# A change to a kernel

A Trainium2 kernel in raw Bass. Each change is traced through the code before it is run; then its result is given, and at the end why.

## The inputs

From the reference program:

~~~python
D_MODEL = 1024
BATCH = 1
SEQ = 256
DEPTH = 2
CTX_LEN = 256
GRID_W = 64
MLA_HEADS = 8
QK_NOPE_DIM = 64
QK_ROPE_DIM = 32
QK_HEAD_DIM = QK_NOPE_DIM + QK_ROPE_DIM
V_HEAD_DIM = 64
Q_LORA_RANK = 256
KV_LORA_RANK = 128
MLA_OUT = MLA_HEADS * V_HEAD_DIM
CONV_DIM = 512
CONV_K = 3
IN_SPLITS = [Q_LORA_RANK,
             Q_LORA_RANK + KV_LORA_RANK,
             Q_LORA_RANK + KV_LORA_RANK + QK_ROPE_DIM,
             Q_LORA_RANK + KV_LORA_RANK + QK_ROPE_DIM + CONV_DIM,
             Q_LORA_RANK + KV_LORA_RANK + QK_ROPE_DIM + 2 * CONV_DIM]
D_IN = Q_LORA_RANK + KV_LORA_RANK + QK_ROPE_DIM + 3 * CONV_DIM
KV_COL_START = Q_LORA_RANK
KV_COL_END = Q_LORA_RANK + KV_LORA_RANK + QK_ROPE_DIM
MIX_WIDTH = MLA_OUT + CONV_DIM
D_FF = 2816
N_MOD = 9
ROPE_BASE = 10000.0
EPS = 1e-6
Q_BLOCK = 128
ATTN_SCALE = 1.0 / math.sqrt(QK_HEAD_DIM)
DEPTH_2 = 1
D_MIX = D_MODEL
ML_HEADS = 4
ML_HEAD_DIM = 128
ML_WIDTH = ML_HEADS * ML_HEAD_DIM
HG_HEADS = 4
CONV_W = 3
def setup_inputs(seed=0):
    out = dict(first_inputs(seed))
    for name, value in second_inputs(seed + 1).items():
        if name != "x":
            out[name + "_2"] = value
    return out
def setup_inputs(seed=0):
    import zlib
    import numpy as np
    out = dict(_drawn_inputs(seed))
    spreads = {}
    factors = {'ctx': 3.245,
     'b_ada': 3.037,
     'q_norm_w': 8.0,
     'kv_norm_w': 8.0,
     'norm1_w_2': 2.976,
     'mlstm_norm_w_2': 14.704,
     'hgrn_lb_logits_2': 8.0,
     'hgrn_norm_w_2': 3.113,
     'norm2_w_2': 6.541}
    for name, (base, spread) in spreads.items():
        noise = np.random.default_rng([zlib.crc32(name.encode()), seed]).standard_normal(out[name].shape)
        drawn = base * np.exp(spread * noise) if base else spread * noise
        out[name] = __import__('jax').numpy.asarray(drawn.astype(out[name].dtype))
    for name, factor in factors.items():
        out[name] = (out[name] * factor).astype(out[name].dtype)
    return out
~~~

## The kernel

This version passes the check below. Parts that the changes do not touch are left out, as marked.

~~~python
from contextlib import ExitStack
import numpy as np
import concourse.bass as bass
from concourse import mybir
F32 = mybir.dt.float32
F32R = mybir.dt.float32r
U32 = mybir.dt.uint32
ACT = mybir.ActivationFunctionType
ALU = mybir.AluOpType
AX_X = mybir.AxisListType.X
P = 128
D = 1024
# ... lines 13 to 41 left out
PARAMS, N_PARAMS = _columns(
# ... lines 43 to 45 left out
    + [("final1", KC), ("c1", 2 * KC), ("b_mod", N_MOD_2 * KC), ("norm_a", KC), ("norm_b", KC),
       ("gate_b", 1), ("qk_conv", 9 * KC), ("ml_norm", MH), ("lb", 2 * 2 * MH), ("hg_norm", MH),
       ("ffn_conv", 9 * 2 * FC), ("final2", KC)])
LEVELS = 7
EARLY_CONSTS = 3 * P + 32 + 2 * LAT + 1
CONSTS, N_CONSTS = _columns(
    [("ident", P), ("ones", P), ("sum_rows", 32), ("perm", P), ("cos", LAT), ("sin", LAT), ("eps", 1),
     ("level", (LEVELS + 1) * P), ("causal", 2 * P)])
# ... lines 54 to 111 left out
HEAD_STEPS = [("rope", 0), ("rope", 1)] + [(what, j) for j in range(HEADS // 2) for what in ("key", "query")]
HEAD_STEPS += [("value", c) for c in range(T // P)]
ROPE_ROWS = P // ROPE
def head_moves(steps, ctx_queries):
    return sum({"rope": ROPE_ROWS * ctx_queries, "key": 0, "query": 2, "value": 1}[what] for what, _ in HEAD_STEPS[:steps])
PROJECTIONS = {
# ... lines 118 to 120 left out
def build_program(nc, stream, sides_in, columns_in, cond_in, x_in, ctx2_in, params_in, consts_in, out, until=None):
    with ExitStack() as stack:
# ... lines 123 to 155 left out
        def sem(name):
            if name not in sems:
                sems[name] = stack.enter_context(nc.semaphore(name))
            return sems[name]
# ... lines 160 to 281 left out
        q_ml = arena[:, 6:8, :].rearrange("p a (b t) -> p (a b) t", b=2)
        k_ml, v_hg = arena[:, 8:12, :], arena[:, 16:20, :]
# ... lines 284 to 304 left out
        for level in range(2, LEVELS):
            at, n = T - (2 * P * MH >> level - 1), 2 * P * MH >> level
# ... lines 307 to 322 left out
        HALVES_B = [(name, c) for name in PROJECTIONS if name != "hg_g" for c in range(4)]
        GATE_UNITS = len(HALVES_B) // 2
        HALVES_BEFORE_UP = DEPTH * (2 * (2 * UP + 8 * len(GROUPS)) + 16 + 8) + 1 + len(HALVES_B) + 8
        gate_h = column_slots.rearrange("p s (k t) -> p (s k) t", t=LAT)
        DECAY_STEPS = (16, 17, 18, 19)
        V_HALVES = [n for n, (name, _) in enumerate(HALVES_B) if name.endswith("_v")]
# ... lines 329 to 405 left out
        def _(pe):
# ... lines 407 to 688 left out
            def mla_and_conv(i):
# ... lines 690 to 733 left out
                for n, (what, j) in enumerate(HEAD_STEPS):
# ... lines 735 to 743 left out
                    if what == "value":
# ... lines 745 to 751 left out
                    elif what == "key":
                        last = nc.tensor.matmul(acc[:, :], w_k[:, j * P:(j + 1) * P], latent[:, 2, :], start=True, stop=True)
                    else:
                        block_ = j if what == "query" else HEADS // 2 + j
# ... lines 756 to 806 left out
            def projections():
# ... lines 808 to 824 left out
                for n, (name, c) in enumerate(HALVES_B):
# ... lines 826 to 836 left out
            def hgrn():
                pe.wait_ge(sem("projected"), len(HALVES_B))
# ... lines 839 to 899 left out
            def mlstm():
                pe.wait_ge(sem("late_consts"), 16)
                pe.wait_ge(sem("gate_rows"), 1)
# ... lines 903 to 914 left out
                pe.wait_ge(sem("conv_silu"), 3)
# ... lines 916 to 921 left out
                def scores(hd):
                    if hd:
                        pe.wait_ge(sem("ml_weighted"), 2 * hd)
                    for c in range(4):
                        last = nc.tensor.matmul(bank[c // 2][:, c % 2 * LAT:(c % 2 + 1) * LAT], k_ml[:, hd, c * P:(c + 1) * P],
                                                q_ml[:, hd, :], start=c % 2 == 0, stop=c % 2 == 1, skip_group_check=True)
# ... lines 928 to 995 left out
        def _(act):
# ... lines 997 to 1012 left out
            def cond_silu(b):
                act.wait_ge(loaded, 16 + 16 * (b + 1))
                nc.scalar.activation(late[:, 0:2 * D], late[:, 0:2 * D], ACT.Silu).then_inc(sem("cond_rows"), 1)
# ... lines 1016 to 1149 left out
            def swiglu(name, norm_name, norm_after):
                f, t0 = FFNS.index(name), START[norm_name]
                def silu(p, j):
                    act.wait_ge(sem("pair_ready"), p + (UP * f + 1))
                    nc.scalar.activation(squares[:, j, t0:], bank[PAIR_BANKS[j][0]][:, 0:T - t0], ACT.Silu).then_inc(sem("silu_ready"), 1)
                def delayed_silu(p=0):
                    act.wait_ge(sem("gate_scaled"), sum(raw_units(other) for other in DELAYED_FFN[:DELAYED_FFN.index(norm_name)]) + p + 1)
                    act.wait_ge(sem("bias_moved"), DELAYED.index(norm_name) + 1)
                    for which, a, b in halves(norm_name):
                        last = nc.scalar.activation(squares[:, p, a:b], squares[:, p, a:b], ACT.Silu, bias=delayed_bias[p][0][which])
# ... lines 1160 to 1171 left out
                for p in range(1, UP):
# ... lines 1173 to 1183 left out
                    else:
                        silu(p - 1, (p - 1) % PAIRS)
# ... lines 1186 to 1191 left out
                down(name, norm_after, lambda: silu(*last), lambda: high(*last), then=THEN.get(norm_after))
# ... lines 1193 to 1218 left out
            def mla_and_conv(i):
# ... lines 1220 to 1240 left out
                for n, (what, j) in enumerate(HEAD_STEPS):
                    if what == "key":
# ... lines 1243 to 1245 left out
                    if what == "rope":
                        act.wait_ge(sem("roped"), 11 * i + 2 + j)
                        for k in range(ROPE_ROWS if t0 == 0 else 0):
                            nc.scalar.activation(q_heads[NOPE:QK, ROPE_ROWS * j + k, 0:CTX], acc[ROPE * k:ROPE * (k + 1), 0:CTX],
                                                 ACT.Copy, scale=SCALE).then_inc(sem(f"query_moved{tag}"), 1)
                    elif what == "query":
                        for s in range(2):
                            nc.scalar.activation(q_heads[0:NOPE, 2 * j + s, t0:], acc[NOPE * s:NOPE * (s + 1), 0:T - t0],
                                                 ACT.Copy, scale=SCALE).then_inc(sem(f"query_moved{tag}"), 1)
                    else:
                        nc.scalar.activation(values[:, j, :], acc[:, :], ACT.Copy).then_inc(sem(f"query_moved{tag}"), 1)
                convert(AT[f"out{i}", 0], 0)
                if i == DEPTH - 1 and until is None:
                    act.wait_ge(sem("h_ready"), h_before(f"norm2{i}") + KC)
                    act.dma_start(x[:, :, 0:CTX], ctx2_in).then_inc(sem("ctx2_loaded"), 16)
                units = attention_units(t0)
                for n in range(len(units) + 2):
                    if n in CONV_STEPS[i]:
                        c = CONV_STEPS[i].index(n)
                        act.wait_ge(sem("conv_gated"), 4 * i + c + 1)
                        nc.scalar.activation(h_hi[:, 4 + c, t0:], squares[:, c, t0:], ACT.Copy).then_inc(sem("conv_high"), 1)
                    if n < len(units):
                        keys = units[n][2]
                        act.wait_ge(sem("negmax"), seen(i) + n + 1)
                        if n >= 3:
                            act.wait_ge(sem("prob_turned"), seen(i) + n - 2)
                        if n >= 4:
                            act.wait_ge(sem("sums_inverted"), seen(i) // 2 + (n - 4) // 2 + 1)
                        nc.scalar.activation(probs[:, n % 3, 0:keys], bank[SCORE_BANKS[n % 3]][:, 0:keys], ACT.Exp,
                                             bias=small[:, n % 4:n % 4 + 1],
                                             accum_out=small[:, 8 + n % 4:9 + n % 4]).then_inc(sem("exp"), 1)
                    m = n - 2
                    if m >= 0:
                        keys = units[m][2]
                        act.wait_ge(sem("prob_turned"), seen(i) + m + 1)
                        if m >= 4:
                            act.wait_ge(sem("attend_sum"), seen(i) // 2 + (m - 4) // 2 + 1)
                        nc.scalar.activation(probs_turned[:, m % 4, 0:keys], bank[6 + m % 2][:, 0:keys], ACT.Copy)\
                            .then_inc(sem("prob_turned_moved"), 1)
                out_product(f"out{i}", f"norm3{i}", AT[f"up2{i}", 0])
            def gate_rows():
                act.wait_ge(sem("gate_abs"), 1)
                own.link(nc.scalar.activation(gate_tmp[0], gate_tmp[0], ACT.Exp, scale=-1.0))
                nc.scalar.activation(gate_tmp[0], gate_tmp[0], ACT.Ln, bias=const("ones", 0, 1)).then_inc(sem("gate_log"), 1)
            def move(n):
                name, c = HALVES_B[n]
                act.wait_ge(sem("projection_sum"), n + 1)
                acc = bank[n % 4]
                if name == "ml_q":
                    last = nc.scalar.activation(q_raw[:, c, :], acc[:, 0:LAT], ACT.Copy)
                elif name == "ml_k":
                    last = nc.scalar.activation(k_raw[:, c, :], acc[:, :], ACT.Copy)
                elif name in ("hg_zf", "hg_zb"):
                    d = int(name == "hg_zb")
                    own.mark(nc.scalar.activation(decay[d][:, c, :], acc[:, :], ACT.Sigmoid))
                    last = nc.scalar.activation(k_hg[d][:, c, :], acc[:, :], ACT.Sigmoid, scale=-1.0)
                elif name == "hg_q":
                    last = nc.scalar.activation(q_hg[:, c, :], acc[:, 0:LAT], ACT.Silu)
                elif name.endswith("_v"):
                    m = V_HALVES.index(n)
                    if m >= 2:
                        act.wait_ge(sem("value_turned"), m - 1)
                    last = nc.scalar.activation(squares[:, m % 2, :], acc[:, :], ACT.Copy)
                else:
                    last = nc.scalar.activation(o_gate[:, c, :], acc[:, 0:LAT], ACT.Sigmoid)
                last.then_inc(sem("projected"), 1)
            def projections():
                act.wait_ge(sem("bound_logits"), 1)
                for k in range(2):
                    own.link(nc.scalar.activation(bounds[:, k, :, :], small[:, 56:64].rearrange("p (d c) -> p d c", d=2), ACT.Sigmoid,
                                                  scale=-1.0 if k else 1.0))
                nc.scalar.activation(small[:, 33:34], bounds[:, 0, 0, 0:1], ACT.Copy).then_inc(sem("bounds"), 1)
                for n in range(len(HALVES_B) + 2):
                    if n + 1 < len(HALVES_B):
                        convert(AT["in", (n + 1) // 2], (n + 1) % 2)
                    if 1 <= n <= len(HALVES_B):
                        move(n - 1)
                    if n - 2 in V_HALVES:
                        m = V_HALVES.index(n - 2)
                        act.wait_ge(sem("value_turned"), m + 1)
                        target, scale = (v_ml[:, :, m, 0:P], 1.0) if m < 4 else (v_hg[:, :, m % 4 * P:(m % 4 + 1) * P], MSCALE)
                        nc.scalar.activation(target, bank[4][:, :].rearrange("p (c f) -> p c f", c=4), ACT.Copy, scale=scale)\
                            .then_inc(sem("value_moved"), 1)
                    if n == DECAY_STEPS[-1] + 1:
                        gate_rows()
                    if n in DECAY_STEPS:
                        own.wait(own.n)
                        d, pair = divmod(DECAY_STEPS.index(n), 2)
# ... lines 1334 to 1344 stand in the diff
            def hgrn():
                def blocks(a, size):
                    return a.rearrange("p h (n two b) -> p h n two b", two=2, b=size)
                for level in range(LEVELS + 1):
                    n, size = level + 1, 1 << level
                    if level == 0:
                        act.wait_ge(sem("projected"), len(HALVES_B))
                    if n > N_FACTORS:
                        act.wait_ge(sem("hg_product"), n - N_FACTORS + 1)
                    q, k = (blocks(f, size) for f in hg_factor[n % N_FACTORS])
                    for merged, sources, half_of, what in ((q, hg_queries, (1, 0), "query"), (k, hg_keys, (0, 1), "key")):
                        act.wait_ge(sem(f"hg_{what}_updated"), level + 1)
                        for d in range(2):
                            last = nc.scalar.activation(merged[:, :, :, half_of[d], :], blocks(sources[d], size)[:, :, :, half_of[d], :], ACT.Copy)
                            own.mark(last) if d == 0 else None
                        own.wait(own.n)
                        last.then_inc(sem(f"hg_{what}_merged"), 1)
# ... lines 1362 to 1367 stand in the diff
                    if hd >= 2:
                        act.wait_ge(sem("hg_out_sum"), hd - 1)
                    nc.scalar.activation(hg_ctx_scores[:, hd % 2, :], bank[hd][:, :], ACT.Copy).then_inc(sem("hg_ctx_moved"), 1)
                    if hd >= 2:
                        convert(AT["out", 0], hd - 2)
                nc.scalar.activation(small[:, 72:73], const("eps"), ACT.Sqrt)
                for hd in range(MH):
                    act.wait_ge(sem("hg_out_sum"), hd + 1)
                    for b in range(2):
                        own.mark(nc.scalar.activation(junk[2 * hd + b], bank[4 + hd][:, b * P:(b + 1) * P], ACT.Square,
                                                      accum_out=hg_sums[:, 2 * hd + b:2 * hd + b + 1]))
                own.wait(own.n)
                nc.scalar.activation(hg_sums, hg_sums, ACT.Sqrt, bias=const("eps"), scale=1.0 / P).then_inc(sem("hg_rms"), 1)
            def mlstm():
                act.wait_ge(sem("u_cols"), 1)
                nc.scalar.activation(small[:, 40:56], small[:, 40:56], ACT.Exp).then_inc(sem("ml_floor"), 1)
                def decays(n):
                    hd, d = n // 2, n % 2
                    act.wait_ge(sem("ml_masked"), n + 1)
                    open_chunk = (2, P, LAT) if d == 0 else (3, 0, P)
                    for c, a, b in ((0, 0, LAT), (1, 0, LAT), open_chunk):
                        u = u_cols[:, MH * (4 * d + c) + hd:MH * (4 * d + c) + hd + 1]
                        own.mark(nc.scalar.activation(ml_decay[d][:, c, a:b], bank[2 + d][:, a:b], ACT.Exp, bias=u, scale=-1.0))
                    for c in range(2):
                        block_ = ml_decay[d][:, 2 + c, c * P:(c + 1) * P]
                        last = nc.scalar.activation(block_, block_, ACT.Exp)
                        if c == 0:
                            own.mark(last)
                    own.wait(own.n)
                    last.then_inc(sem("ml_decayed"), 1)
                decays(0)
                decays(1)
                for n in range(2 * MH):
                    if n + 2 < 2 * MH:
                        decays(n + 2)
                    if n >= 1:
                        num_out(n - 1)
                    if 1 <= n < 1 + MH:
                        high("hg", n - 1)
                nc.scalar.activation(small[:, 72:73], const("eps"), ACT.Sqrt)
                num_out(2 * MH - 1)
                own.wait(own.n)
                nc.scalar.activation(ml_sums, ml_sums, ACT.Sqrt, bias=const("eps"), scale=1.0 / P).then_inc(sem("ml_rms"), 1)
                act.wait_ge(sem("ml_rinv"), 1)
                for hd in range(MH):
                    nc.scalar.activation(ml_rows[:, hd, 0, :], ml_rows[:, hd, 0, :], ACT.Copy, scale=ml_sums[:, 2 * hd:2 * hd + 1])\
                        .then_inc(sem("ml_scaled0"), 1)
                for hd in range(MH):
                    high("ml", hd)
                out_product("out", "norm_b", AT["up", 0])
            def num_out(n):
                hd, d = n // 2, n % 2
                if d == 0:
                    act.wait_ge(sem("ml_rec"), n + 1)
                    for b in range(2):
                        last = nc.scalar.activation(ml_rows[:, hd, b, :], bank[4][:, b * V1:b * V1 + P], ACT.Copy, scale=ml_rec[:, 0, b:b + 1])
                        if b == 0:
                            own.mark(last)
                    own.wait(own.n)
                    last.then_inc(sem("ml_moved0"), 1)
                else:
                    act.wait_ge(sem("ml_moved1"), hd + 1)
                    for b in range(2):
                        own.mark(nc.scalar.activation(junk[2 * hd + b], ml_rows[:, hd, b, :], ACT.Square,
                                                      accum_out=ml_sums[:, 2 * hd + b:2 * hd + b + 1]))
            def high(part, hd):
                act.wait_ge(sem(f"{part}_gated"), hd + 1)
                source, chunk = (hg_out, hd) if part == "hg" else (ml_out, MH + hd)
                nc.scalar.activation(h_hi[:, chunk, CTX:], source[:, hd, :], ACT.Copy).then_inc(sem("out_high"), 1)
            def conv_ffn():
                def move(p, j, first=False):
                    act.wait_ge(sem("up_sum"), p + 1)
                    if not first:
                        act.wait_ge(sem("product_b"), p + 1)
                    for part in range(2):
                        source = bank[PAIR_BANKS[j][part]][:, 0:LAT]
                        centre = param("ffn_conv", 4 * 2 * FC + part * FC + p, 1)
                        last = nc.scalar.activation(acc_b[j][part], source, ACT.Copy, scale=centre)
                    last.then_inc(sem("up_moved"), 1)
                def gate(p, j):
# ... lines 1448 to 1450 left out
                    nc.scalar.activation(gate_bank[p % 2], acc_b[j][0], ACT.Silu).then_inc(sem("gate_b"), 1)
# ... lines 1452 to 1470 left out
            nc.scalar.activation(cond[:, :, CENTRE:CENTRE + 2], param("c1").rearrange("p (k c) -> p k c", c=2), ACT.Silu)\
# ... lines 1472 to 1486 left out
        def _(dve):
# ... lines 1488 to 1793 left out
            def mla_and_conv(i):
# ... lines 1795 to 1854 left out
                for n, (what, j) in enumerate(HEAD_STEPS):
                    if what == "rope":
                        rope_products(j)
                    if what == "key":
# ... lines 1859 to 1900 left out
            def segments(a, backwards):
                v = a.rearrange("p (s t) -> p s t", s=2)
                return v[:, :, ::-1] if backwards else v
            def gate_rows(part):
                g, log_f, forward, backward = squares[:, 3, :], gate_tmp[0], gate_tmp[1], gate_tmp[2]
                sums = [forward[0:MH, :], backward[0:MH, :]]
                u_back = arena[0:MH, 43, :]
                maxima = [rms[0:MH, :], rinv[0:MH, :]]
                if part == 0:
                    dve.wait_ge(sem("qk_conv"), 8)
                    nc.vector.scalar_tensor_tensor(log_f, g, -1.0, g, ALU.mult, ALU.max).then_inc(sem("gate_abs"), 1)
                elif part == 1:
                    dve.wait_ge(sem("gate_log"), 1)
                    own.link(nc.vector.scalar_tensor_tensor(log_f, g, 0.0, log_f, ALU.min, ALU.subtract))
                elif part == 2:
                    own.mark(nc.vector.tensor_copy(sums[0], log_f[32:32 + MH, :]))
                    own.mark(nc.vector.tensor_copy(segments(sums[1], False), segments(log_f[96:96 + MH, :], True)))
                    own.link(nc.vector.tensor_copy(segments(u_back, False), segments(g[64:64 + MH, :], True)))
                elif part == 3:
                    for d in range(2):
                        own.link(nc.vector.tensor_tensor_scan(sums[d], sums[d], sums[d], 0.0, ALU.add, ALU.bypass))
                elif part == 4:
                    own.mark(nc.vector.tensor_tensor(u_rows[0], g[0:MH, :], sums[0], ALU.subtract))
                    own.link(nc.vector.tensor_tensor(u_back, u_back, sums[1], ALU.subtract))
                elif part == 5:
                    for d, u in enumerate((u_rows[0], u_back)):
                        own.link(nc.vector.tensor_tensor_scan(maxima[d], u, u, 0.0, ALU.max, ALU.bypass))
                elif part == 6:
                    for d in range(2):
                        own.link(nc.vector.scalar_tensor_tensor(sums[d][:, CTX:], maxima[d][:, CTX:], -1.0, sums[d][:, CTX:],
                                                                ALU.mult, ALU.subtract))
                else:
                    own.mark(nc.vector.tensor_copy(segments(u_rows[1], False), segments(u_back, True)))
                    for a, rows in ((maxima, m_rows), (sums, floor_rows)):
                        own.mark(nc.vector.tensor_copy(rows[0], a[0][:, CTX:]))
                        own.mark(nc.vector.tensor_copy(rows[1], a[1][:, CTX:][:, ::-1]))
                    own.wait(own.n)
                    nc.vector.memset(small[:, 39:40], 0.0).then_inc(sem("gate_rows"), 1)
            def qk_conv(group, c):
                dve.wait_ge(sem("projected"), 4 * group + c + 1)
                windows = [(q_raw[:, c, :], q_ml[:, c, :], ROWS, GRID)] if group == 0 else \
                    [(k_raw[:, c, CTX:], k_ml[:, c, CTX:], ROWS, GRID), (k_raw[:, c, 0:CTX], k_ml[:, c, 0:CTX], 1, CTX)]
                for source, target, rows, cols in windows:
                    source, target = (a.rearrange("p (r c) -> p r c", c=cols) for a in (source, target))
                    own.link(nc.vector.tensor_scalar(target, source, param("qk_conv", KC * 4 + 4 * group + c, 1), None, ALU.mult))
                    for tap, (ro, co), (ri, ci) in taps(rows, cols):
                        to = target[:, ro, co]
                        own.link(nc.vector.scalar_tensor_tensor(to, source[:, ri, ci], param("qk_conv", KC * tap + 4 * group + c, 1), to,
                                                                ALU.mult, ALU.add))
                dve.sem_inc(sem("qk_conv"), 1)
            def context_keys(d, c):
                dve.wait_ge(sem("bounds"), 1)
                dve.wait_ge(sem("projected"), 16)
                own.mark(nc.vector.tensor_scalar(k_hg[d][:, c, :], k_hg[d][:, c, :], bounds[:, 1, d, c:c + 1], None, ALU.mult))
                dve.wait_ge(sem("decays"), 4 * d + c + 1)
                part = decay[d][:, c, 1:CTX] if d == 0 else decay[d][:, c, 0:CTX - 1]
                run = part[:, ::-1] if d == 0 else part
                own.link(nc.vector.tensor_tensor_scan(run, run, run, 1.0, ALU.mult, ALU.bypass))
                keys = hg_ctx_keys[d][:, c, 0:CTX - 1] if d == 0 else hg_ctx_keys[d][:, c, 1:CTX]
                own.link(nc.vector.tensor_tensor(keys, keys, part, ALU.mult))
            def first_queries(d, c):
                dve.wait_ge(sem("projected"), 17 + c)
                own.wait(own.n)
                last = nc.vector.tensor_tensor(hg_queries[d][:, c, :], q_hg[:, c, :], decay[d][:, c, CTX:], ALU.mult)
                own.mark(last)
            def diagonal_keys(c):
                nc.vector.tensor_tensor(hg_diagonal[:, c, :], hg_keys[0][:, c, :], hg_keys[1][:, c, :], ALU.add).then_inc(sem("hg_diagonal"), 1)
            def first_totals(d):
                a = decay[d][:, :, CTX:].rearrange("p h (n two) -> p h n two", two=2)
                own.mark(nc.vector.tensor_tensor(hg_totals[0][:, d * MH * P:(d + 1) * MH * P].rearrange("p (h n) -> p h n", h=MH),
                                                 a[:, :, :, 0], a[:, :, :, 1], ALU.mult))
            def later_totals():
                for level in range(1, LEVELS):
                    parts = hg_totals[level - 1].rearrange("p (n two) -> p n two", two=2)
                    own.link(nc.vector.tensor_tensor(hg_totals[level], parts[:, :, 0], parts[:, :, 1], ALU.mult))
            def projections():
                own.link(nc.vector.memset(v_ml[:, :, :, P:V1], 1.0))
                dve.wait_ge(sem("gate_sum"), 1)
                own.link(nc.vector.tensor_scalar(squares[:, 3, :], bank[6][:, :], param("gate_b"), None, ALU.add))
                for n in range(len(HALVES_B) - 1):
# ... lines 1981 to 1988 stand in the diff
                        context_keys((n - 18) // 4, (n - 18) % 4)
                    if 21 <= n < 28:
                        gate_rows(n - 20)
                    if 23 <= n < 31:
                        first_queries((n - 23) // 4, (n - 23) % 4)
                    if 26 <= n < 30:
                        diagonal_keys(n - 26)
                for d in range(2):
                    first_totals(d)
                own.wait(own.n)
                later_totals()
                dve.sem_inc(sem("hg_query_updated"), 1)
                dve.sem_inc(sem("hg_key_updated"), 1)
            def hgrn():
                dve.wait_ge(sem("late_consts"), 16)
                def blocks(a, size):
                    return a.rearrange("p h (n two b) -> p h n two b", two=2, b=size)
                def totals(size):
                    if size == 1:
                        return [decay[d][:, :, CTX:].rearrange("p h (n two) -> p h n two", two=2) for d in range(2)]
                    of = hg_totals[size.bit_length() - 2].rearrange("p (d h n two) -> p d h n two", d=2, h=MH, two=2)
                    return [of[:, d] for d in range(2)]
                def update(what, level):
                    size = 1 << level
                    shape = [P, MH, LAT // (2 * size), size]
                    dve.wait_ge(sem(f"hg_{what}_merged"), level + 1)
                    own.wait(own.n)
                    for d in range(2):
                        target, half = (hg_queries[d], 1 - d) if what == "query" else (hg_keys[d], d)
                        part = blocks(target, size)[:, :, :, half, :]
                        other = totals(size)[d][:, :, :, 1 - half].unsqueeze(3).broadcast_to(shape)
                        last = nc.vector.tensor_tensor(part, part, other, ALU.mult)
                        own.mark(last) if d == 0 else None
                    own.wait(own.n)
                    last.then_inc(sem(f"hg_{what}_updated"), 1)
                def place(n):
                    stage = HG_STAGES[n]
                    dve.wait_ge(sem("hg_product"), n + 1)
                    for c in range(2):
                        scores = bank[4 + 2 * (n % 2) + c][:, :].rearrange("p (h t) -> p h t", h=MH)
                        own.wait(own.n) if n == 0 else None
                        if stage == LEVELS:
                            last = nc.vector.tensor_copy(hg_scores[:, :, c, (1 - c) * P:(2 - c) * P], scores)
                        else:
                            level = LEVELS if stage == "diagonal" else stage
                            mask = const("level", level * P, P).bitcast(U32).unsqueeze(1).broadcast_to([P, MH, P])
                            last = nc.vector.copy_predicated(hg_scores[:, :, c, c * P:(c + 1) * P], mask, scores)
                        if c == 0:
                            own.mark(last)
                    own.wait(own.n)
                    last.then_inc(sem("hg_placed"), 1)
                for level in range(LEVELS):
                    update("query", level)
                    update("key", level)
                    place(level)
                update("query", LEVELS)
                place(LEVELS)
                place(LEVELS + 1)
                for sub in range(2):
                    convert(AT["out", 0], sub)
            def mlstm():
                dve.wait_ge(sem("u_turned"), 1)
                own.link(nc.vector.tensor_copy(small[:, 40:56], bank[2][:, 2 * 4 * MH:3 * 4 * MH]))
                nc.vector.tensor_copy(u_cols, bank[2][:, 0:2 * 4 * MH]).then_inc(sem("u_cols"), 1)
                dve.wait_ge(sem("u_cols"), 1)
                def mask(n):
                    hd, d = n // 2, n % 2
                    dve.wait_ge(sem("ml_max"), n + 1)
                    if n >= 2:
                        dve.wait_ge(sem("ml_weighted"), n - 1)
                    for c in range(2):
                        u = u_cols[:, MH * (4 * d + 2 + c) + hd:MH * (4 * d + 2 + c) + hd + 1]
                        last = nc.vector.scalar_tensor_tensor(ml_decay[d][:, 2 + c, c * P:(c + 1) * P], const("causal", d * P, P), u,
                                                              bank[2 + d][:, c * P:(c + 1) * P], ALU.add, ALU.subtract)
                        if c == 0:
                            own.mark(last)
                    own.wait(own.n)
                    last.then_inc(sem("ml_masked"), 1)
                def weigh(n):
                    hd, d = n // 2, n % 2
                    dve.wait_ge(sem("ml_score"), hd + 1)
                    dve.wait_ge(sem("ml_decayed"), n + 1)
                    if n >= 2:
                        dve.wait_ge(sem("ml_num_sum"), n - 1)
                    own.mark(nc.vector.scalar_tensor_tensor(ml_weight[d][:, 0:2, :], bank[0][:, :].rearrange("p (c t) -> p c t", c=2), MSCALE,
                                                            ml_decay[d][:, 0:2, :], ALU.mult, ALU.mult))
# ... lines 2075 to 2264 left out
def lay_params(a):
# ... lines 2266 to 2284 left out
    put("qk_conv", columns(a["mlstm_conv_w_2"][0].reshape(-1)))
# ... lines 2286 to 2291 left out
def lay_consts():
# ... lines 2293 to 2315 left out
    for j in range(LEVELS):
        put_at = (s >> (j + 1) == t >> (j + 1)) & (s >> j != t >> j)
        out[:, CONSTS["level"][0] + j * P:CONSTS["level"][0] + (j + 1) * P] = put_at
    out[:, CONSTS["level"][0] + LEVELS * P:CONSTS["level"][0] + (LEVELS + 1) * P] = s == t
# ... lines 2320 to 2396 left out
~~~

## The check

Each version is built for the chip and then run in the instruction-level simulator with its race detector on. The run must end, and the outputs must be finite and agree with the reference within bounds. A version can fail by a data race, a semaphore race, a deadlock, NaN or inf, wrong values, a read of memory that it has not written, or a refusal by the build. The simulator fills memory that was never written with NaN and refuses most reads of bytes that still belong to an earlier tile. The race detector takes semaphore waits and drains, with what follows from them, as order. Queue order serves between TensorE's matmuls and transposes, except in the row-tile case below; on another engine it does not order a compute instruction's write after an earlier compute instruction's read, whatever the distance. It also counts as data races, when nothing orders them, two engines on one PSUM bank and 32-partition quadrant, reads included; two matmuls from different row tiles of one tiling mode into one bank and quadrant; and two Pool instructions in which different Q7 cores both read or both write the same 16 partitions, the cores being counted from each operand's start partition. A wait on an engine's compute instruction covers its earlier compute instructions. Most reads of SBUF or PSUM bytes last written under another tensor's name are refused, padding included.

## Change 1, to the kernel above

~~~diff
--- before.py
+++ after.py
@@ -1334,11 +1334,6 @@
                         for cc in (2 * pair, 2 * pair + 1):
                             nc.scalar.activation(decay[d][:, cc, :], decay[d][:, cc, :], ACT.Identity, bias=bounds[:, 0, d, cc:cc + 1],
                                                  scale=bounds[:, 1, d, cc:cc + 1]).then_inc(sem("decays"), 1)
-                    silu = n - (len(HALVES_B) - 2)
-                    if 0 <= silu < 3:
-                        act.wait_ge(sem("qk_conv"), 8)
-                        what = (q_ml, k_ml[:, 0:2, :], k_ml[:, 2:4, :])[silu]
-                        nc.scalar.activation(what, what, ACT.Silu).then_inc(sem("conv_silu"), 1)
             def gate_out(hd):
                 act.wait_ge(sem("hg_gate_sum"), hd + 1)
                 nc.scalar.activation(g_gate[:, hd, :], bank[hd][:, 0:LAT], ACT.Silu).then_inc(sem("hg_gate_moved"), 1)
@@ -1362,6 +1357,10 @@
                     hd = (level - 2) // 2
                     if level % 2 == 0 and level:
                         gate_out(hd)
+                    if level in (1, 3, 5):
+                        act.wait_ge(sem("qk_conv"), 8)
+                        what = (q_ml, k_ml[:, 0:2, :], k_ml[:, 2:4, :])[level // 2]
+                        nc.scalar.activation(what, what, ACT.Silu).then_inc(sem("conv_silu"), 1)
                 gate_out(MH - 1)
                 for hd in range(MH):
                     act.wait_ge(sem("hg_ctx_sum"), hd + 1)
@@ -1981,8 +1980,10 @@
                     convert(AT["in", (n + 1) // 2], (n + 1) % 2)
                     if n < KC:
                         final_update(n)
-                    if 8 <= n < 16:
+                    if 8 <= n < 15:
                         qk_conv((n - 8) // 4, n % 4)
+                    if n == 20:
+                        qk_conv(1, 3)
                     if n == 18:
                         gate_rows(0)
                     if 18 <= n < 26:
~~~

### Trace

1. The diff, hunk by hunk.
 - ACT `projections()`: removes three Silu activations over `q_ml` and `k_ml`, each with a wait `qk_conv` >= 8 and an increment of `conv_silu`. They ran at n = len(HALVES_B)-2 and the two trips after it.
 - ACT `hgrn()`: the same three go into the level loop at levels 1, 3 and 5.
 - DVE `projections()`: the condition `8 <= n < 16` becomes `8 <= n < 15`, and `qk_conv(1, 3)` is issued at n == 20 instead of n == 15. It touches `k_raw[:, 3]`, `k_ml[:, 3]` and semaphore `qk_conv`.

2. ACT side, counts. Levels run 0 to 7. At 1, 3 and 5, `level // 2` is 0, 1, 2, selecting `q_ml`, `k_ml[:, 0:2, :]` and `k_ml[:, 2:4, :]`. `conv_silu` still gains 3. Its printed waiter is `pe.wait_ge(sem("conv_silu"), 3)` in PE `mlstm`. Does ACT `hgrn` now need something that PE issues after that wait? The ACT level loop waits on `hg_product` and the `hg_..._updated` semaphores, and `gate_out` waits on `hg_gate_sum`. The names place these with the `hgrn` parts of PE and DVE, though the PE lines are left out. The printed lines show no cycle here.

3. ACT side, operands. `q_ml` is arena slots 6 to 7 and `k_ml` is slots 8 to 11. Could `hgrn` buffers overlap them? The views of `hg_factor` are left out. The passing code holds these values until PE `mlstm` reads them as `k_ml[:, hd, ...]` and `q_ml[:, hd, :]`, so both had to survive `hgrn` already. An in-place Silu keeps the same bytes. Its order after the convolution is the wait `qk_conv` >= 8, which covers every DVE write once the count is exact.

4. DVE side, calls to `qk_conv`. Each call ends with `dve.sem_inc(sem("qk_conv"), 1)`. At n = 8..11 group 0 with c = 0..3 gives counts 1 to 4. At n = 12, 13, 14 group 1 with c = 0, 1, 2 gives 5, 6, 7. At n = 15, 16, 17 nothing is added. The eighth increment belongs to n == 20.

5. Who needs 8 before then? At n == 18 the loop body runs `gate_rows(0)`. Part 0 opens with `dve.wait_ge(sem("qk_conv"), 8)`, then writes `log_f` with `scalar_tensor_tensor` and increments `gate_abs`. This wait sits on the DVE queue itself. At that point DVE has issued seven `qk_conv` increments, so the value is 7.

6. Could the eighth arrive by another path? The only printed increment of `qk_conv` is the `dve.sem_inc` at the end of the function. The eight calls add up exactly to the passing constant 8, so no second source is implied. ACT only waits on that semaphore. The eighth call stands two trips later in the same instruction stream. The Trainium skill's architecture page describes each engine as having its own instruction stream and program counter, so DVE cannot reach n == 20 while it is held at n == 18.

7. Does the loop really reach n = 18? It is `range(len(HALVES_B) - 1)`, and the same body has branches such as `23 <= n < 31` for `first_queries`. That branch must reach n = 30 for all eight calls, so 18 is reached. Before it, the waits for `qk_conv(1, 2)` need `projected` >= 7, which the passing order already supplied earlier.

8. Effect on the others. `gate_abs` stays 0. ACT `gate_rows()` at n = DECAY_STEPS[-1] + 1 = 20 waits for `gate_abs` >= 1 and stops. ACT then moves no further halves, so `projected` stalls as well. PE `hgrn` waits for `projected` at len(HALVES_B) and never passes. Nothing upstream depends on timing that could release DVE.

9. The data of the postponed call. `qk_conv(1, 3)` reads `k_raw[:, 3]` five trips later. Whether another tensor reuses that space in between cannot be told, since the layout of `k_raw` is left out. The question matters only after the block, and execution never gets there.

10. Weighing. The relocated Silu steps show no fault in the printed lines. The postponed convolution makes DVE wait at n = 18 for a count of 8 that its own later instruction at n = 20 would complete. This is certain on every schedule and comes ahead of any possible reuse problem. The forecast is a deadlock.

Verdict before the run: it deadlocks (chance of passing: 2 in 100).

### Result

The version deadlocked.

~~~text
DeadlockException: Deadlock detected!
simulate(): machine quiescent with 26 timeline(s) still parked — deadlock:
  core 0 I-11011: parked on SemWait { wait: SyncWait { sync_type: semaphore, id: 117, ant_name: Some("half_ready"), wait_mode: sem_ge_imm, wait_value: Some(342), wait_reg: None }, receive_overhead_ns: 29 }
  core 0 I-16306: parked on SemWait { wait: SyncWait { sync_type: semaphore, id: 235, ant_name: Some("gate_abs"), wait_mode: sem_ge_imm, wait_value: Some(1), wait_reg: None }, receive_overhead_ns: 8 }
  core 0 I-20639: parked on SemWait { wait: SyncWait { sync_type: semaphore, id: 238, ant_name: Some("qk_conv"), wait_mode: sem_ge_imm, wait_value: Some(8), wait_reg: None }, receive_overhead_ns: 7 }
[cut]
~~~

## Trying a fix

Steps 5 and 6 found this fault: I-20639 is the DVE wait for `qk_conv` >= 8 inside `gate_rows(0)`, and I-16306 the ACT wait for `gate_abs` >= 1 of step 8. I-11011, at `half_ready` 342, is likely PE starved behind them. The eighth call must precede n == 18.

~~~diff
--- before.py
+++ after.py
@@ -1983,5 +1983,5 @@
                     if 8 <= n < 15:
                         qk_conv((n - 8) // 4, n % 4)
-                    if n == 20:
+                    if n == 16:
                         qk_conv(1, 3)
                     if n == 18:
~~~

The eighth increment now comes two trips before `gate_rows(0)`, so its wait for 8 is met on the same queue. The convolution stays one trip later than in the passing kernel, and the Silu steps stay in `hgrn()`. The remaining risks are reuse of `k_raw[:, 3]` within that trip and a left-out reader ahead of the moved Silu steps. Both look small: `gate_rows(0)` still follows all eight calls. Chance of passing: 85 in 100.

The patched version passed the check.

The run confirms that a `qk_conv(1, 3)` at n == 16 frees the wait and that the check accepts the Silu steps in `hgrn()`; the patched version was not run on a chip. It cures the fault but gives up four of the five trips of delay. "must precede n == 18" is too strict: the call need only come before `gate_rows(0)`, which could also move. The reading of `half_ready` was a guess at left-out lines.

## Why change 1 failed

A wait on an engine's queue can be met only by increments issued before it there or made by another engine. `qk_conv` has no other incrementer in the printed lines, so all eight calls must come before `gate_rows(0)`. The rule comes from the code and from in-order issue on one engine. The first passing kernel was protected because `8 <= n < 16` made all eight calls by n == 15.

A chip would hang too: the Trainium skill's page on hangs names unsatisfiable semaphore waits as a cause.

The trace in hindsight. The forecast was right. Steps 4 to 6 decided it, and step 8 also predicted the ACT stall that the message shows. Steps 2, 3 and 9 rested partly on left-out lines: the PE `hgrn` waits, the `hg_factor` views and the layout of `k_raw`. The patched version keeps the moved Silu steps and issues the last convolution at n == 16 against 15, so the check accepts the Silu move and a delay of one trip. The five-trip delay itself was not run to its end, so the question of step 9 stays open for it.

To carry over. When a producer call is postponed within one engine's unrolled loop, list every wait on its semaphore on that same engine and check that the count each one asks for is issued before it or comes from another engine. Check also any wait on another engine that has to pass before the postponed call can be reached.
